# A change to a kernel

A Trainium2 kernel in raw Bass. Each change is traced through the code before it is run; then its result is given, and at the end why.

## The inputs

From the reference program:

~~~python
D_MODEL = 1024
BATCH = 1
SEQ = 512
DEPTH = 1
HEAD_DIM = 64
ATT_WIDTH = D_MODEL // 2
RWKV_WIDTH = D_MODEL - ATT_WIDTH
ATT_HEADS = ATT_WIDTH // HEAD_DIM
RWKV_HEADS = RWKV_WIDTH // HEAD_DIM
MIX_WIDTH = ATT_WIDTH + RWKV_WIDTH
DILATED_PATTERNS = ((128, 1), (512, 4), (2048, 16))
DECAY_LORA = 64
AAA_LORA = 64
GATE_LORA = 128
SHIFT_WIDTH = 3 * RWKV_WIDTH + DECAY_LORA + AAA_LORA + GATE_LORA
IN_WIDTH = 3 * ATT_WIDTH + SHIFT_WIDTH
PEER_N_KEYS = 128
PEER_N_EXPERTS = PEER_N_KEYS * PEER_N_KEYS
PEER_HEADS = 8
PEER_KEY_DIM = 256
PEER_TOPK = 16
PEER_TOKEN_BLOCK = 128
NORM_EPS = 1e-6
LNX_EPS = 64e-5
MASK_VALUE = -1e30
RET_W = 3 * D_MODEL // 8
RET_HEADS = RET_W // HEAD_DIM
HGRN_W = 3 * D_MODEL // 8
HGRN_HEADS = HGRN_W // HEAD_DIM
HGRN_DK = HEAD_DIM
GLA_W = D_MODEL // 4
GLA_HEADS = GLA_W // HEAD_DIM
GLA_DK = HEAD_DIM // 2
GLA_QK = GLA_HEADS * GLA_DK
GLA_GATE_RANK = 16
GLA_TAU = 16.0
D_MIX = RET_W + HGRN_W + GLA_W
CHUNK = 64
ROPE_BASE = 10000.0
def setup_inputs(seed=0):
    out = dict(first_inputs(seed))
    for name, value in second_inputs(seed + 1).items():
        if name != "x":
            out[name + "_2"] = value
    return out
def setup_inputs(seed=0):
    import zlib
    import numpy as np
    out = dict(_drawn_inputs(seed))
    spreads = {}
    factors = {'norm1_g': 4.017,
     'q_norm_g': 8.0,
     'k_norm_g': 8.0,
     'w_decay_up': 6.894,
     'k_k': 3.93,
     'k_a': 3.237,
     'lnx_g': 8.0,
     'lnx_b': 8.0,
     'norm2_g': 8.0,
     'peer_w_query': 3.061,
     'peer_sub_keys1': 3.006,
     'peer_sub_keys2': 3.229,
     'peer_u': 3.38,
     'peer_v': 3.004,
     'norm_mix_2': 5.812,
     'norm_ffn_2': 6.405,
     'ret_norm_2': 8.0,
     'hgrn_norm_2': 8.0,
     'gla_ba_2': 8.0,
     'gla_norm_2': 8.0,
     'router_group_b_2': 8.0,
     'router_expert_b_2': 34.868,
     'norm_final_2': 8.861}
    for name, (base, spread) in spreads.items():
        noise = np.random.default_rng([zlib.crc32(name.encode()), seed]).standard_normal(out[name].shape)
        drawn = base * np.exp(spread * noise) if base else spread * noise
        out[name] = jnp.asarray(drawn.astype(out[name].dtype))
    for name, factor in factors.items():
        out[name] = (out[name] * factor).astype(out[name].dtype)
    return out
~~~

## The kernel

This version passes the check below. Parts that the changes do not touch are left out, as marked.

~~~python
from contextlib import ExitStack
import math
import numpy as np
import concourse.bass as bass
from concourse import mybir
ALU = mybir.AluOpType
ACT = mybir.ActivationFunctionType
AX = mybir.AxisListType
F32 = mybir.dt.float32
F32R = mybir.dt.float32r
I32 = mybir.dt.int32
U32 = mybir.dt.uint32
P = 128
S = 512
TT = S // P
D = 1024
KD = D // P
# ... lines 18 to 24 left out
MOE_EXTRA = 16
MOE_PAIRS = (N_EXPERTS + MOE_EXTRA) // 2
MOE_PLAIN = N_EXPERTS - MOE_EXTRA
# ... lines 28 to 45 left out
RC = 64
# ... lines 47 to 100 left out
class Core:
    def __init__(self, nc, dram, ctx):
        self.nc, self.dram, self.ctx = nc, dram, ctx
        self.names = {}
        self.retired, self.cleared = [], []
        self.bank = [ctx.enter_context(nc.psum_tensor(f"bank{i}", [P, S], F32)) for i in range(8)]
# ... lines 107 to 110 left out
    def sems(self, ctx, *names):
        held = ExitStack()
        found = []
        for name in names:
            n = self.names[name] = self.names.get(name, 0) + 1
            found.append(held.enter_context(self.nc.semaphore(name if n == 1 else f"{name}_{n}")))
        ctx.callback(self.retire, found, held)
        return found if len(found) > 1 else found[0]
# ... lines 119 to 149 left out
RING = 3
class WeightRing:
    def __init__(self, core, items):
        self.core, self.items, self.issued = core, items, 0
        self.memory = ExitStack()
        self.slots = core.sb("weight_slots", [P, RING, KD * S], ctx=self.memory, side="right")
        self.loaded = [core.ctx.enter_context(core.nc.semaphore(f"weight_loaded{i}")) for i in range(RING)]
        self.used = core.ctx.enter_context(core.nc.semaphore("weight_used"))
    def view(self, i):
        n = self.items[i].shape[1]
        return self.slots[:, i % RING, 0:KD * n].rearrange("p (k n) -> p k n", k=KD)
# ... lines 161 to 170 stand in the diff
    return ap.unsqueeze(2).to_broadcast([ap.shape[0], ap.shape[1], n])
def tiled(ap, n):
    return ap.unsqueeze(1).to_broadcast([ap.shape[0], n, ap.shape[1]])
def allocate(core):
    nc = core.nc
    core.x = core.sb("x", [P, KD, S])
    core.vec = core.sb("vec", [P, NVEC])
    core.ident = core.sb("ident", [P, P])
    core.ones = core.sb("ones", [P, P])
    core.headones = core.sb("headones", [P, P])
    core.mod = core.sb("mod", [P, 12 * KD])
    core.gain = core.sb("gain", [P, 4 * KD])
    core.root = core.sb("root", [P, S])
    core.h_rows = nc.dram_tensor("h_rows_kept", (S, D), F32, kind="Internal").ap()
    core.x_kept = nc.dram_tensor("x_kept", (P, KD * S), F32, kind="Internal").ap()
    core.cond_kept = nc.dram_tensor("cond_kept", (1, D), F32, kind="Internal").ap()
    core.answered = nc.dram_tensor("answered", (2 * S, D), F32, kind="Internal").ap()
# ... lines 188 to 196 left out
class Modulation:
    FIRST, NEEDED, QUARTERS = 28, 16, 64
    def __init__(self, core, st):
        self.core, self.at, self.conds = core, {}, [None, core.sb("cond_2", [P, D], ctx=st)[:, :]]
        self.dotted, self.added = core.sems(st, "mod_dotted", "mod_added")
        self.parts_added, self.next = 0, 0
    def lend(self, st, first, last, slots):
        loaded = [self.core.sems(st, f"mod_loaded{i}") for i in range(len(slots))]
# ... lines 205 to 207 left out
    def load(self, sp, n):
        to, loaded, _, other = self.at[n]
        if other is not None:
            sp.wait_ge(self.dotted, 2 * (other + 1))
        sp.dma_start(to, self.core.dram["ada_rows"][n, :, :]).then_inc(loaded, 16)
# ... lines 213 to 219 left out
    def dot(self, dve, q):
        n, f = divmod(q, 2)
        rows, loaded, count, _ = self.at[n]
# ... lines 223 to 225 left out
        dve.scalar_tensor_tensor(out=row, in0=row, scalar=1.0, in1=self.conds[q // 48], op0=ALU.mult, op1=ALU.mult,
                                 accum_out=self.core.mod[:, q:q + 1]).then_inc(self.dotted, 1)
    def finish(self, dve, lo, hi, norms):
        core = self.core
        dve.wait_ge(self.dotted, hi)
        at = VEC_AT["ada_b"][0]
        dve.tensor_tensor(core.mod[:, lo:hi], core.mod[:, lo:hi], core.vec[:, at + lo:at + hi], ALU.add).then_inc(self.added, 1)
        self.parts_added += 1
        dve.wait_ge(self.added, self.parts_added)
        for j in norms:
            scale = 48 * (j // 2) + 24 * (j % 2) + 8
            g = ("norm1_g", "norm2_g", "norm_mix_2", "norm_ffn_2")[j]
            dve.scalar_tensor_tensor(out=core.gain[:, j * KD:(j + 1) * KD], in0=core.mod[:, scale:scale + KD], scalar=1.0,
                                     in1=core.col(g, 0, KD), op0=ALU.add, op1=ALU.mult).then_inc(self.added, 1)
# ... lines 240 to 252 stand in the diff
    def begin(self, sp, scaled):
        sp.wait_ge(self.kept, 16)
        sp.wait_ge(scaled, KD)
        sp.dma_start(self.cond, self.core.cond_kept.rearrange("a n -> (a n)").partition_broadcast(P)).then_inc(self.cond_loaded, 16)
    def load(self, sp, upto):
        for j in range(self.issued, min(upto, self.LAST - self.FIRST)):
            n, f = divmod(self.FIRST + j, 2)
            if j >= self.PLACES:
# ... lines 261 to 268 stand in the diff
        if c not in self.AT:
            return
        j = self.made
# ... lines 272 to 277 left out
        dve.scalar_tensor_tensor(out=row, in0=row, scalar=1.0, in1=self.cond, op0=ALU.mult, op1=ALU.mult,
                                 accum_out=self.core.mod[:, q:q + 1]).then_inc(self.dotted, 1)
    def finish(self, dve):
        core, lo, hi = self.core, self.FIRST, self.LAST
        at = VEC_AT["ada_b"][0]
        dve.wait_ge(self.dotted, hi - lo)
        dve.tensor_tensor(core.mod[:, lo:hi], core.mod[:, lo:hi], core.vec[:, at + lo:at + hi], ALU.add).then_inc(self.added, 1)
# ... lines 285 to 287 left out
def stage_first(core, zr, qk, v, h, m, bias, bias_loaded):
    nc, ring, x, bank = core.nc, core.ring, core.x, core.bank
# ... lines 290 to 303 left out
    gain, shift, rms = core.gain[:, 0:8], core.mod[:, 0:8], core.root
    with ExitStack() as st:
        r_hi, r_lo = [core.sb(n, [P, KD, S], F32R, ctx=st) for n in ("rhs_hi", "rhs_lo")]
# ... lines 307 to 321 left out
        r_upper, r_split, w_upper, w_split, chunk_used, bank_full = core.sems(
# ... lines 323 to 327 left out
        with nc.Block() as block:
# ... lines 329 to 405 left out
            def _(act):
# ... lines 407 to 413 left out
                def upper(c):
# ... lines 415 to 474 left out
            def _(dve):
# ... lines 476 to 481 left out
                def lower(c):
# ... lines 483 to 487 left out
                def shift_over(i):
                    _, at, tiles = PLAN[i]
                    for f in range(tiles):
                        u, ps = at + f, tile_bank(i, f)
# ... lines 492 to 556 left out
def stage_project(core, first, plan, rhs, only_dve=False, norm=None, root=None, router=None, ahead=None, later=None, rest=None):
    nc, ring = core.nc, core.ring
    items = tiles_of(core, first, plan)
# ... lines 560 to 565 left out
    with ExitStack() as st:
        r_hi, r_lo = [core.sb(n, [P, KD, S], F32R, ctx=st) for n in ("rhs_hi", "rhs_lo")]
        w_hi, w_lo = [core.sb(n, [P, CH, S], F32R, ctx=st) for n in ("w_hi", "w_lo")]
        r_upper, r_split, w_upper, w_split, chunk_used, act_emptied, dve_emptied = core.sems(
            st, "r_upper", "r_split", "w_upper", "w_split", "chunk_used", "act_emptied", "dve_emptied")
        low_summed, high_summed = core.sems(st, "low_rows_summed", "high_rows_summed")
        bank_full, scaled, shifted, squared, summed, logged = core.sems(st, "bank_full", "norm_scaled", "shifted", "squared", "norm_summed", "logged")
# ... lines 573 to 575 left out
        def evacuate(eng, i, mine, emptied):
            if i < len(items) - 1:
                eng.wait_ge(chunk_used, (i + 1) * KD)
            for f, rows, width, evac in items[i][1]:
                if mine(f):
                    if i == len(items) - 1:
                        eng.wait_ge(bank_full, f + 1)
                    evac(eng, core.bank[i % 2 * BANKS + f][0:rows, 0:width], f).then_inc(emptied, 1)
# ... lines 584 to 590 left out
        with nc.Block() as block:
            @block.sync
            def _(sp):
                core.clear_used(sp)
                if ahead is not None:
                    ahead.load(sp)
                    ring.load(sp, first + RING)
                    rest.keep_x(sp)
                    sp.wait_ge(r_split, KD)
                    ahead.load_restart(sp)
                if rest is not None:
# ... lines 602 to 609 stand in the diff
                if router is not None:
                    router.load(sp)
            @block.scalar
            def _(act):
                def upper(i, k):
                    c, w = i * KD + k, ring.view(first + i)
# ... lines 616 to 619 left out
                    act.activation(w_hi[:, c % CH, 0:w.shape[2]], w[:, k, :], ACT.Copy).then_inc(w_upper, 1)
                def row(k):
                    if norm is not None:
                        act.wait_ge(scaled, k + 1)
                        act.activation(rhs[:, k, :], rhs[:, k, :], ACT.Identity, bias=norm[1][:, k:k + 1]).then_inc(shifted, 1)
                        act.wait_ge(shifted, k + 1)
                    act.activation(r_hi[:, k, :], rhs[:, k, :], ACT.Copy).then_inc(r_upper, 1)
                def split(i, k):
# ... lines 628 to 642 left out
                if root is not None:
                    act.wait_ge(r_split, KD)
# ... lines 645 to 652 left out
                if router is not None:
                    act.wait_ge(r_split, KD)
# ... lines 655 to 659 left out
            def _(dve):
                def lower(i, k):
# ... lines 662 to 665 left out
                def row_lower(k):
                    dve.wait_ge(r_upper, k + 1)
                    dve.tensor_tensor(r_lo[:, k, :], rhs[:, k, :], r_hi[:, k, :].bitcast(F32), ALU.subtract).then_inc(r_split, 1)
                def split(i, k):
# ... lines 670 to 687 left out
                if root is not None:
                    for to, of in ((4, 5), (6, 7)):
                        dve.wait_ge(squared, of + 1)
                        dve.tensor_tensor(rhs[:, to, :], rhs[:, to, :], rhs[:, of, :], ALU.add).then_inc(high_summed, 1)
# ... lines 692 to 696 left out
            def _(pool):
                if root is not None:
                    pool.wait_ge(squared, 4)
                    for to, of in ((0, 1), (2, 3)):
                        pool.tensor_tensor(rhs[:, to, :], rhs[:, to, :], rhs[:, of, :], ALU.add).then_inc(low_summed, 1)
                    pool.wait_ge(low_summed, 2)
# ... lines 703 to 708 stand in the diff
            @block.tensor
            def _(pe):
                for i, (kind, tiles) in enumerate(items):
# ... lines 712 to 715 left out
                    for k in range(KD):
                        c = i * KD + k
                        if i == 0:
                            pe.wait_ge(r_split, k + 1)
                        pe.wait_ge(w_split, c + 1)
                        if k == KD - 1:
                            pe.sem_inc(ring.used, 1)
# ... lines 723 to 752 left out
def attention_bias(core, st):
    lent = core.ring.slots[:, 1:3, :].rearrange("p r n -> p (r n)")
    return ([lent[:, j * TT * S:(j + 1) * TT * S].rearrange("p (i t) -> p i t", i=TT) for j in range(BIASES)],
            core.sems(st, *[f"bias_loaded{j}" for j in range(BIASES)]))
def stage_attention(core, qk, v, att, m, bias, bias_loaded):
    nc, bank = core.nc, core.bank
# ... lines 759 to 762 left out
    with ExitStack() as st:
# ... lines 764 to 768 left out
        scored, biased, topped, raised, turned, copied, mixed, inverse, scaled, out_turned, stored, cond_kept = core.sems(
# ... lines 770 to 772 left out
        turn_bank = lambda u: bank[4 + u % 2]
        with nc.Block() as block:
# ... lines 775 to 859 left out
            def _(act):
                def copy_turned(u):
# ... lines 862 to 864 left out
                    act.activation(probT[:, u % 2, :, :], turn_bank(u)[:, :].rearrange("p (j t) -> p j t", j=TT), ACT.Copy).then_inc(copied, 1)
                def store(p):
                    act.wait_ge(out_turned, p + 1)
                    act.activation(att[:, p, :], bank[7][:, :], ACT.Copy).then_inc(stored, 1)
# ... lines 869 to 878 left out
def inputs_to_dram(inputs):
# ... lines 880 to 886 left out
    rows = lambda name: a[name][0]
    dram = {"vec": np.concatenate(cols, 1), "xT": a["x"][0].T, "positions": a["positions_2"]}
# ... lines 889 to 893 left out
        dram[name] = rows(src)
# ... lines 895 to 906 left out
    return {k: np.ascontiguousarray(v) for k, v in dram.items()}
def build(nc, dram, out):
    with ExitStack() as ctx:
        core = Core(nc, dram, ctx)
        cuts = lambda w, widths: [w[:, sum(widths[:i]):sum(widths[:i + 1])] for i in range(len(widths))]
        IN1 = [512, 512, 512, 512, 512, 512, 256]
# ... lines 913 to 922 stand in the diff
        first_block(core, 0, mixed)
        second_block(core, 13, mixed, out)
        core.give_back()
def first_block(core, first, mixed):
# ... lines 927 to 949 left out
def stage_rwkv_scan(core, zr, sig, a, kk, sel, restart, mixed, m):
    nc, bank = core.nc, core.bank
    R, K, V = 0, 4, 8
    ROUNDS, NC, NL = 8, S // RC, len(RLEVELS)
# ... lines 954 to 958 left out
    with ExitStack() as st:
# ... lines 960 to 966 left out
        lent = core.ring.slots[:, :, :].rearrange("p r (j t) -> p (r j) t", t=S)
        own = [work[:, i, :] for i in range(21)]
        lent = [lent[:, i, :] for i in range(8 * RING)]
# ... lines 970 to 973 left out
        ahat, y0, u_sb, states, gain = own[14:19]
# ... lines 975 to 1033 left out
        with nc.Block() as block:
# ... lines 1035 to 1057 left out
            def _(dve):
# ... lines 1059 to 1092 left out
                def gram(n, g):
# ... lines 1094 to 1100 left out
                    else:
                        to = (ka, m_rb[n % 2], m_rk[n % 2])[g - 2]
                        dve.tensor_tensor(units(to), out, tiled(mask_of(n, 0 if g == 2 else 1), 2 * TT), ALU.mult).then_inc(gram_out, 1)
                def level(n, l, h):
# ... lines 1105 to 1109 left out
                    to = columns(off[n % 2][l][:, h * 4 * RC:(h + 1) * 4 * RC], m, early).rearrange("p (i b) w -> p i b w", i=TT)
                    ps = compact(z_bank[h][:, 0:2 * RC], m).rearrange("p (i b) w -> p i b w", i=TT)
# ... lines 1112 to 1157 left out
                def norm(f):
# ... lines 1159 to 1207 left out
                for n in range(ROUNDS):
                    ahead = n + 1 < ROUNDS
# ... lines 1210 to 1617 left out
def stage_residual(core, first, src, gate, router=None, later=None):
    x = core.x
    def evac(half):
        def f(eng, psum, t):
            k = 4 * half + t
            return eng.scalar_tensor_tensor(out=x[:, k, :], in0=psum, scalar=gate[:, k:k + 1], in1=x[:, k, :],
                                            op0=ALU.mult, op1=ALU.add)
        return f
    stage_project(core, first, [("T", [evac(0)] * 4), ("T", [evac(1)] * 4)], src, only_dve=True, root=core.root if router is None else None, router=router, later=later)
# ... lines 1627 to 1635 left out
        self.rest = scratch[:, 0, 2 * N_KEYS:4 * N_KEYS].rearrange("p (a n) -> p a n", a=2)
# ... lines 1637 to 1748 left out
def stage_peer(core, first, mixed):
    nc, bank, x, ring = core.nc, core.bank, core.x, core.ring
    h2 = mixed
    DEPTH, AHEAD = 8, 2
    OWN, LENT = 7, 2
# ... lines 1754 to 1758 left out
    gain, shift = core.gain[:, 8:16], core.mod[:, 24:32]
# ... lines 1760 to 1764 left out
    LAST = 116
# ... lines 1766 to 1771 left out
    earlier = {n: mine[i - 1] if i else None for mine in users for i, n in enumerate(mine)}
    landed = {n: 16 * (i + 1) for mine in users for i, n in enumerate(mine)}
    with ExitStack() as st:
# ... lines 1775 to 1786 left out
        lent = ring.slots[:, (first + 2) % RING, :].rearrange("p (j d) -> p j d", j=LENT)
        rows = [own[:, j, :] for j in range(OWN)] + [lent[:, j, :] for j in range(LENT)]
        arrived = [core.ctx.enter_context(nc.semaphore(f"rows_arrived{j}")) for j in range(OWN + LENT)]
# ... lines 1790 to 1809 left out
        def shaped(u):
            kind = units[u][0]
            ps = unit_bank(u)
# ... lines 1813 to 2058 left out
def second_block(core, first, mixed, out):
    nc = core.nc
    with ExitStack() as st:
        zg = core.sb("zg", [P, 14, S], ctx=st)
        v = core.sb("v2", [P, TT, D], ctx=st)
        zt = core.sb("zt", [P, 9, S], ctx=st)
# ... lines 2065 to 2078 stand in the diff
class MixerAhead:
    HUGE = 2.0 ** 60
    TURN = 2.0 * math.pi
    C1 = 6.28125
# ... lines 2083 to 2092 stand in the diff
        self.logs = core.sb("log_decay", [P, 4, S], ctx=st)
        self.cos, self.sin = [core.sb(name, [P, S], ctx=st)[:, :] for name in ("cos", "sin")]
        self.lb = core.sb("lower_bound", [P, 3, 3], ctx=st)
        self.freq = core.sb("inv_freq", [P, 1], ctx=st)
        self.wa2 = core.sb("wa2", [16, P], ctx=st)
        self.low, self.u, self.turns, self.rot, self.restart = mixed[:, 0:3, :], mixed[:, 3:6, :], mixed[:, 5, :], mixed[:, 6, 0:P], mixed[:, 7, :]
        self.turned = [mixed[:, i, :] for i in range(6)]
        self.keys = zg[:, 3:6, :]
        (self.angles_loaded, self.wa_loaded, self.rot_loaded, self.restart_loaded, self.step_sem, self.lb_shift, self.lb_raised, self.sig_done, self.floored,
         self.u_full, self.u_biased, self.u_abs, self.u_logged, self.q_raised, self.reduced, self.turned_angle, self.logged, self.low_logged,
         self.sine_done, self.cosine_done, self.rot_full, self.rot_added) = core.sems(
# ... lines 2104 to 2106 left out
    def load(self, sp):
        dram = self.core.dram
        sp.dma_start(self.sin.bitcast(I32), dram["positions"].rearrange("a t -> (a t)").partition_broadcast(P)).then_inc(self.angles_loaded, 16)
        sp.dma_start(self.freq[:, :], dram["inv_freq"]).then_inc(self.angles_loaded, 16)
        sp.dma_start(self.wa2[:, :], dram["wa2"]).then_inc(self.wa_loaded, 16)
# ... lines 2112 to 2119 left out
    def on_scalar(self, act, c, emptied_by):
        core, zg, keys, logs, low, u = self.core, self.zg, self.keys, self.logs, self.low, self.u
# ... lines 2122 to 2134 left out
        if 29 <= c < 32:
            if c == 29:
                emptied_by(act, self.QUERIES)
            act.activation(zg[:, c - 29, :], zg[:, c - 29, :], ACT.Silu).then_inc(self.q_raised, 1)
# ... lines 2139 to 2154 left out
    def on_vector(self, dve, c, r_split, emptied_by):
        core, zg, zt, keys, logs, low, u, lb = self.core, self.zg, self.zt, self.keys, self.logs, self.low, self.u, self.lb
# ... lines 2157 to 2190 left out
        if 22 <= c < 25:
# ... lines 2192 to 2196 left out
            dve.sem_inc(self.floored, 1)
# ... lines 2198 to 2218 left out
        if 48 <= c < 51 or 54 <= c < 57:
            i = c - 48 if c < 51 else c - 51
            if i % 3 == 0:
                dve.wait_ge(self.turned_angle, 2)
                emptied_by(dve, self.ROT_QUERIES if i == 0 else self.ROT_KEYS)
            dve.tensor_tensor(self.turned[i], zt[:, i, :], sin, ALU.mult).then_inc(self.sine_done, 1)
        for i in range(6):
            if c == self.ROT_ADD[i]:
# ... lines 2227 to 2233 stand in the diff
        pool.wait_ge(self.turned_angle, 2)
        for i in range(6):
            pool.wait_ge(self.sine_done, i + 1)
            pool.tensor_tensor(self.zt[:, i, :], self.zt[:, i, :], self.cos, ALU.mult).then_inc(self.cosine_done, 1)
    def on_tensor(self, pe, c, act_emptied, n_act):
        bank = self.core.bank
        if c == 22:
            pe.wait_ge(self.wa_loaded, 16)
            pe.wait_ge(act_emptied, sum(n_act[:self.LOW_RANK + 1]))
            pe.matmul(bank[self.U_BANK][:, :], self.wa2[:, :], self.zg[0:16, 13, :], start=True, stop=True).then_inc(self.u_full, 1)
        if c == 48:
            pe.wait_ge(self.u_biased, 1)
        for i in range(6):
            if c == self.ROT_AT[i]:
                pe.wait_ge(self.sine_done, i + 1)
# ... lines 2249 to 2264 stand in the diff
        ret_total = core.sb("ret_total", [P, 3, NC], ctx=st)
        logs, restart = ahead.logs, ahead.restart
        vh = core.sb("v_heads", [P, 8, NC, HD], ctx=st)
        more = core.sb("mix_work", [P, 12, S], ctx=st)
        place = [lent[:, i * S:(i + 1) * S] for i in range(8)] + [more[:, i, :] for i in range(12)] + [core.root[:, :]]
# ... lines 2270 to 2274 left out
        keys = zg[:, 3:6, :]
        sq = [zg[:, 0, :], zg[:, 1, :], zg[:, 2, :], zg[:, 9, :], zg[:, 10, :], zg[:, 3, :], zg[:, 4, :], zg[:, 5, :]]
        ROWS = [3, 4, 5, 6, 7, 0, 1, 2]
        gates = [zg[:, 6, :], zg[:, 7, :], zg[:, 8, :], zg[:, 11, :], zg[:, 12, :], zt[:, 6, :], zt[:, 7, :], zt[:, 8, :]]
        GAINS = [("hgrn_norm_2", 0), ("hgrn_norm_2", 1), ("hgrn_norm_2", 2), ("gla_norm_2", 0), ("gla_norm_2", 1),
# ... lines 2280 to 2290 stand in the diff
        SCORES = 7 * GATED + 14
        def score_no(g, j, n=0):
            return 7 * g + j if g < GATED else 7 * GATED + 2 * j + n if g == GLA else SCORES + g - RET
        def rows_to(g):
            return g if g <= GLA else g + 1
        score_of = lambda g, n=0: score[(g + n) % 2]
        v_of = lambda g, n=0: vh[:, 3 + g + n if g <= GLA else g - RET, :, :].rearrange("p c d -> p (c d)")
# ... lines 2298 to 2302 left out
        Y_BANKS = lambda g, n: bank[5] if n else bank[7]
# ... lines 2304 to 2307 left out
        with nc.Block() as block:
            @block.sync
            def _(sp):
                core.clear_used(sp)
                def heads_of_v(first, last, sem):
                    for h in range(2):
                        for p in range(2):
                            src = v[half_rows(p), :, :].rearrange("p i (f h d) -> p i f h d", h=2, d=HD)[:, :, first:last, h, :]
                            dst = vh[half_rows(h), first:last, :, :].rearrange("q f (i p) d -> q i f p d", p=2)[:, :, :, p, :]
                            for i in range(TT):
                                sp.dma_start(dst[:, i, :, :], src[:, i, :, :]).then_inc(sem, 16)
                sp.dma_start(picks[:, :, :], core.dram["mix_picks"]).then_inc(picks_loaded, 16)
                heads_of_v(3, 8, v_first)
                sp.dma_start(within[:, :, :], core.dram["ret_within"]).then_inc(loaded, 16)
                sp.dma_start(query_decay[:, :, :], core.dram["ret_query"]).then_inc(loaded, 16)
# ... lines 2323 to 2328 stand in the diff
                sp.wait_ge(v_last, 256)
            @block.scalar
            def _(act):
                def exponents(g, l):
                    act.wait_ge(upper, NL * g + l + 1)
                    act.wait_ge(lower, NL * g + l + 1)
                    act.activation(dec[l % 3], dec[l % 3], ACT.Exp).then_inc(dec_raised, 1)
                def ends(g):
                    act.wait_ge(summed, 2 * g + 1)
                    if g >= 2:
                        act.wait_ge(stated, g - 1)
# ... lines 2340 to 2343 left out
                    act.activation(total[g % 2][:, :, 1:NC], tiled(cum[g % 2][:, 2 * RC - 1:S:RC], HD), ACT.Exp).then_inc(ends_raised, 1)
                def copy_keys(g):
# ... lines 2346 to 2352 stand in the diff
                    for n in pairs(g):
                        j = rows_to(g) + n
# ... lines 2355 to 2374 stand in the diff
                for r in range(3):
                    spread = act.activation(by_column(dec[r]), tiled(ret_total[:, r, :], HD), ACT.Copy)
# ... lines 2377 to 2382 stand in the diff
                def logs_of(j):
                    act.wait_ge(rms_full, j + 1)
                    act.activation(sq[j], bank[SQUARE_BANKS[j]][:, :], ACT.Ln, scale=1.0 / HD, bias=1e-6).then_inc(rms_logged, 1)
                def roots_of(first, last):
                    for j in range(first, last):
# ... lines 2388 to 2409 left out
            def _(dve):
                def prepare(g):
                    source = logs[:, g, :]
                    if g >= 2:
                        dve.wait_ge(lower, NL * (g - 1))
                        dve.wait_ge(upper, NL * (g - 1))
                        dve.wait_ge(ends_raised, 3 * (g - 1))
                        dve.wait_ge(ke_turned, rows_to(g - 2) + 1)
                        dve.wait_ge(stated, g - 1)
# ... lines 2419 to 2461 left out
                def merge(g, j):
                    for n in pairs(g):
# ... lines 2464 to 2472 left out
                        else:
                            m = MIX_LEVELS[j - 1]
                            ps = bank[no % 4][:, 0:S // 2].rearrange("p (u b w) -> p u b w", u=NC, w=m)
                            to = columns(score_of(g, n), m, 1).rearrange("p (u b) w -> p u b w", u=NC)
# ... lines 2477 to 2531 left out
                for r in range(3):
# ... lines 2533 to 2535 left out
                    dve.tensor_tensor(units(qe[g % 2]), units(zt[:, r, :]), tiled(query_decay[:, r, :], NC), ALU.mult).then_inc(qe_ready, 1)
# ... lines 2537 to 2539 left out
                    if g == RET:
                        dve.wait_ge(y_full, rows_to(GLA) + 2)
# ... lines 2542 to 2553 left out
            def _(pe):
                def score_products(g, j):
# ... lines 2556 to 2560 left out
                    for n in pairs(g):
# ... lines 2562 to 2564 left out
                        to = bank[no % 4]
                        for c in range(NC):
                            for h in range(2):
                                r = quarter(2 * n + h) if g == GLA else half_rows(h)
                                k, q = chunk(keys_in, c, r), chunk(queries_in, c, r)
                                if j == 0:
                                    mm = pe.matmul(chunk(to, c, half_rows(h)), k, q, start=True, stop=True)
                                else:
# ... lines 2573 to 2582 stand in the diff
                            for h in range(2):
                                if g == GLA:
                                    r = quarter(2 * n + h)
                                    mm = pe.matmul(to[half_rows(h), c * 32:c * 32 + 32], chunk(ke[g % 2], c, r), core.ident[r, r], start=True, stop=True)
# ... lines 2587 to 2590 left out
                def key_values(g):
                    pe.wait_ge(ke_copied, rows_to(g) + len(pairs(g)))
                    if g >= 1:
                        pe.wait_ge(stated, g)
                    pe.wait_ge(v_first if g < RET else v_last, 256)
                    for n in pairs(g):
                        for c in range(NC):
                            for h in range(2):
                                r = half_rows(h)
                                if g == GLA:
                                    k = keN[g % 2][r, n * 32 * NC + c * 32:n * 32 * NC + (c + 1) * 32]
                                    to = by_column(bank[6])[quarter(2 * n + h), :, c]
                                else:
                                    k, to = chunk(keN[g % 2], c, r), by_column(bank[6])[r, :, c]
                                mm = pe.matmul(to, k, chunk(v_of(g, n), c, r), start=True, stop=True)
                    mm.then_inc(kv_full, 1)
                def rows(g):
                    pe.wait_ge(stated, g + 1)
                    pe.wait_ge(qe_ready, g + 1)
                    pe.wait_ge(merged, SCORES + g - RET + 1 if g >= RET else score_no(g, NL, 1 if g == GLA else 0) + 1)
                    for n in pairs(g):
                        j = rows_to(g) + n
                        to = Y_BANKS(g, n)
                        if n == 0 and j >= 1:
                            pe.wait_ge(squared, j - (1 if g == RET else 0))
                        for c in range(NC):
                            for h in range(2):
                                r = half_rows(h)
                                pe.matmul(chunk(to, c, r), chunk(v_of(g, n), c, r), chunk(score_of(g, n), c, r), start=True, stop=c == 0)
                            for h in range(2):
                                if c >= 1:
                                    r = quarter(2 * n + h) if g == GLA else half_rows(h)
                                    mm = pe.matmul(chunk(to, c, half_rows(h)), by_column(states[g % 2])[r, :, c - 1], chunk(qe[g % 2], c, r), start=False, stop=True)
                        mm.then_inc(y_full, 1)
                def squares(j):
                    pe.wait_ge(squared, max(j, rows_to(RET) - 1) + 1)
# ... lines 2627 to 2631 left out
                def within_products(r):
                    for c in range(NC):
                        for h in range(2):
                            mm = pe.matmul(chunk(bank[r], c, half_rows(h)), chunk(zt[:, 3 + r, :], c, half_rows(h)), chunk(zt[:, r, :], c, half_rows(h)),
                                           start=True, stop=True)
                    mm.then_inc(scored, 1)
                for g in range(RET):
# ... lines 2639 to 2644 stand in the diff
                    key_values(g)
                pe.wait_ge(merged, SCORES)
                for r in range(3):
                    within_products(r)
                rows(GLA)
                turn_keys(RET)
# ... lines 2651 to 2656 left out
                pe.wait_ge(ke_copied, rows_to(RET + 1) + 1)
# ... lines 2658 to 2665 left out
class Router:
    def __init__(self, core):
        self.core = core
# ... lines 2669 to 2673 left out
        core = self.core
# ... lines 2675 to 2692 left out
        core = self.core
        self.gain, self.shift = gain, shift
# ... lines 2695 to 2703 left out
        self.earlier = core.sb("earlier", [P, P], ctx=st)
# ... lines 2705 to 2712 left out
    def load(self, sp):
        dram, loaded = self.core.dram, self.loaded
        sp.dma_start(self.w[:, :, :], dram["router_w"].rearrange("(k p) n -> p k n", p=P)).then_inc(loaded, 16)
        sp.dma_start(self.b[:, :], dram["router_b"].rearrange("a n -> (a n)").partition_broadcast(P)).then_inc(loaded, 16)
        sp.dma_start(self.iota[:, :], dram["iota16"]).then_inc(loaded, 16)
        sp.dma_start(self.earlier[:, :], dram["earlier"]).then_inc(loaded, 16)
        sp.dma_start(self.table[:, :], dram["dispatch"]).then_inc(loaded, 16)
        sp.dma_start(self.fold[:, :], dram["rw_eye"]).then_inc(loaded, 16)
        for m in range(MOE_FIRST):
            self.load_unit(sp, m, self.weights[:, m, :])
        sp.wait_ge(loaded, 96)
# ... lines 2724 to 2738 left out
        for to, of in ((0, 1), (2, 3)):
# ... lines 2740 to 2743 left out
        for n, (to, of) in enumerate(((4, 5), (6, 7))):
# ... lines 2745 to 2748 left out
    def score(self, pe, squares, x_ready, last):
        x, weighted, ones = self.core.x, self.weighted, self.sum_column
        lower, upper = self.score_bank[0:RC, :], self.score_bank[RC:P, :]
# ... lines 2752 to 2773 left out
def pair_order():
    plain, mixed = MOE_PLAIN // 2, MOE_EXTRA
    order = list(range(3))
    rest = iter(range(3, plain))
# ... lines 2778 to 2789 left out
def stage_experts(core, router, out, buf):
    nc, bank, T, N = core.nc, core.bank, MOE_T, MOE_PAIRS
    r = router
    iota, earlier, table = r.iota, r.earlier, r.table
# ... lines 2794 to 2800 left out
    def used(m):
        n, part = divmod(m, 2 * MOE_UNITS)
        return MOE_UNITS * n + part // 2 + 1
    with ExitStack() as st:
# ... lines 2805 to 2853 left out
        rows = r.weights[:, 0:TT, :].rearrange("p i (j d) -> p i j d", j=2)
# ... lines 2855 to 3244 left out
    dram = {k[3:]: nc.dram_tensor(k, a.shape, mybir.dt.from_np(a.dtype), kind="ExternalInput").ap() for k, a in arrays.items()}
# ... lines 3246 to 3249 left out
~~~

## The check

Each version is built for the chip and then run in the instruction-level simulator with its race detector on. The run must end, and the outputs must be finite and agree with the reference within bounds. A version can fail by a data race, a semaphore race, a deadlock, NaN or inf, wrong values, a read of memory that it has not written, or a refusal by the build. The simulator fills memory that was never written with NaN and refuses most reads of bytes that still belong to an earlier tile. The race detector takes semaphore waits and drains, with what follows from them, as order. Queue order serves between TensorE's matmuls and transposes, except in the row-tile case below; on another engine it does not order a compute instruction's write after an earlier compute instruction's read, whatever the distance. It also counts as data races, when nothing orders them, two engines on one PSUM bank and 32-partition quadrant, reads included; two matmuls from different row tiles of one tiling mode into one bank and quadrant; and two Pool instructions in which different Q7 cores both read or both write the same 16 partitions, the cores being counted from each operand's start partition. A wait on an engine's compute instruction covers its earlier compute instructions. Most reads of SBUF or PSUM bytes last written under another tensor's name are refused, padding included.

## Change 1, to the kernel above

~~~diff
--- before.py
+++ after.py
@@ -161,10 +161,12 @@
     def load(self, sp, upto):
         while self.issued < min(upto, len(self.items)):
             i = self.issued
+            self.issued += 1
+            if self.items[i] is None:
+                continue
             if i >= RING:
                 sp.wait_ge(self.used, i - RING + 1)
             sp.dma_start(self.view(i), self.items[i].rearrange("(k p) n -> p k n", p=P)).then_inc(self.loaded[i % RING], 16)
-            self.issued += 1
     def arrived(self, pe, i):
         pe.wait_ge(self.loaded[i % RING], 16 * (i // RING + 1))
 def repeat(ap, n):
@@ -240,13 +242,14 @@
             self.parts_added += 1
 class LaterModulation:
     FIRST, LAST, PLACES = 64, 96, 3
-    AT = list(range(14, 78, 2))
+    AT = [14 + 13 * j // 8 for j in range(32)]
     def __init__(self, core, st):
         self.core, self.made = core, 0
         flat_x = core.x[:, :, :].rearrange("p k t -> p (k t)")
         self.x, self.rows, self.cond = flat_x, [flat_x[:, i * D:i * D + D] for i in range(self.PLACES)], flat_x[:, self.PLACES * D:(self.PLACES + 1) * D]
         self.kept, self.back, self.cond_loaded, self.dotted, self.added = core.sems(st, "x_kept", "x_back", "cond_loaded", "later_dotted", "later_added")
         self.loaded = core.sems(st, *[f"later_loaded{i}" for i in range(self.PLACES)])
+        self.rejoined = core.sems(st, "rows_rejoined")
         self.issued = 0
     def keep_x(self, sp):
         sp.dma_start(self.core.x_kept, self.x).then_inc(self.kept, 16)
@@ -261,8 +264,12 @@
                 sp.wait_ge(self.dotted, j - self.PLACES + 1)
             sp.dma_start(self.rows[j % self.PLACES], self.core.dram["ada_rows"][n, :, f * D:f * D + D]).then_inc(self.loaded[j % self.PLACES], 16)
             self.issued = j + 1
+    def rejoin(self, pool, upper, lower, split):
+        pool.wait_ge(split, KD)
+        pool.wait_ge(self.dotted, self.LAST - self.FIRST)
+        for k in range(KD):
+            pool.tensor_tensor(self.core.x[:, k, :], upper[:, k, :].bitcast(F32), lower[:, k, :].bitcast(F32), ALU.add).then_inc(self.rejoined, 1)
     def return_x(self, sp):
-        sp.wait_ge(self.dotted, self.LAST - self.FIRST)
         sp.dma_start(self.x, self.core.x_kept).then_inc(self.back, 16)
         sp.wait_ge(self.back, 16)
     def dots(self, dve, c):
@@ -602,8 +609,7 @@
                     rest.begin(sp, scaled)
                     for i in range(len(plan)):
                         ring.load(sp, first + RING + i + 1)
-                        rest.load(sp, 4 * i + 4)
-                    rest.return_x(sp)
+                        rest.load(sp, 5 * i + 5)
                 ring.load(sp, first + len(plan) + RING)
                 if ahead is not None:
                     ahead.all_loaded(sp)
@@ -703,6 +709,8 @@
                     pool.tensor_tensor(rhs[:, 0, :], rhs[:, 0, :], rhs[:, 2, :], ALU.add).then_inc(low_summed, 1)
                 if ahead is not None:
                     ahead.on_pool(pool)
+                if rest is not None:
+                    rest.rejoin(pool, r_hi, r_lo, r_split)
                 if router is not None:
                     router.clear_columns(pool)
                     router.sum_rows(pool, rhs, squared)
@@ -913,10 +921,10 @@
         IN1_ORDER = [0, 1, 6, 3, 4, 5, 2]
         in1 = cuts(dram["w_in"], IN1)
         IN2 = [384] * 8 + [256, 256, 272]
-        IN2_ORDER = [5, 10, 4, 2, 0, 1, 6, 9, 8, 3, 7]
+        IN2_ORDER = [5, 10, 4, 2, 0, 1, 6, 8, 9, 3, 7]
         in2 = cuts(dram["w_in2"], IN2)
         core.ring = WeightRing(core, [in1[i] for i in IN1_ORDER] + cuts(dram["w_out"], [512] * 2)
-                               + cuts(dram["w_query"], [512] * 4) + [in2[i] for i in IN2_ORDER]
+                               + cuts(dram["w_query"], [512] * 4) + [in2[i] for i in IN2_ORDER] + [None]
                                + cuts(dram["w_out2"], [512] * 2))
         allocate(core)
         mixed = core.sb("mixed", [P, KD, S])
@@ -2065,14 +2073,16 @@
         into = lambda z, at, n: ("T", [copy_to(lambda f: z[:, at + f, :])] * n)
         rows = lambda at, n: ("N", copy_to(lambda t: v[:, t, at:at + n]))
         plan = [into(zg, 3, 3), ("T", [copy_to(lambda f: zg[:, 11 + f, :])] * 2 + [copy_to(lambda f: zg[0:16, 13, :])]), into(zg, 0, 3),
-                rows(0, 384), into(zt, 0, 3), into(zt, 3, 3), rows(384, 384), rows(768, 256), into(zg, 9, 2), into(zt, 6, 3), into(zg, 6, 3)]
+                rows(0, 384), into(zt, 0, 3), into(zt, 3, 3), rows(384, 384), into(zg, 9, 2), rows(768, 256)]
+        gate_tiles = [zt[:, 6 + f, :] for f in range(3)] + [zg[:, 6 + f, :] for f in range(3)]
+        rest = LaterModulation(core, st)
         ahead = MixerAhead(core, st, zt, zg, mixed)
-        stage_project(core, first, plan, mixed, norm=(core.gain[:, 16:24], core.mod[:, 48:56]), ahead=ahead, rest=LaterModulation(core, st))
-        stage_mixer(core, zt, zg, v, mixed, core.ring.slots[:, (first + len(plan) - 1) % RING, :], ahead)
+        stage_project(core, first, plan, mixed, norm=(core.gain[:, 16:24], core.mod[:, 48:56]), ahead=ahead, rest=rest)
+        stage_mixer(core, zt, zg, v, mixed, core.ring.slots[:, (first + len(plan) - 1) % RING, :], ahead, first + len(plan), gate_tiles, rest)
     with ExitStack() as st:
         router = Router(core)
         router.allocate(st, core.gain[:, 24:32], core.mod[:, 72:80])
-        stage_residual(core, first + 11, mixed, core.mod[:, 64:72], router)
+        stage_residual(core, first + 12, mixed, core.mod[:, 64:72], router)
         core.ring.memory.close()
         router.experts_semaphores()
         stage_experts(core, router, out, mixed)
@@ -2083,10 +2093,10 @@
     C2 = 0.0019350051879882812
     C3 = TURN - C1 - C2
     MAGIC = 12582912.0
-    KEYS, LOW_RANK, QUERIES, ROT_QUERIES, ROT_KEYS, GLA_QUERIES = 0, 1, 2, 4, 5, 8
-    ROT_AT = [64, 65, 68, 69, 72, 78]
-    ROT_BANK = [2, 3, 2, 3, 7, 7]
-    ROT_ADD = [69, 70, 73, 74, 77, 83]
+    KEYS, LOW_RANK, QUERIES, ROT_QUERIES, ROT_KEYS, GLA_QUERIES = 0, 1, 2, 4, 5, 7
+    ROT_AT = [57, 58, 61, 62, 65, 66]
+    ROT_BANK = [6, 7, 6, 7, 6, 7]
+    ROT_ADD = [62, 63, 66, 67, 70, 71]
     U_BANK = 3
     def __init__(self, core, st, zt, zg, mixed):
         self.core, self.zt, self.zg = core, zt, zg
@@ -2227,7 +2237,7 @@
                 dve.wait_ge(self.rot_full, i + 1)
                 dve.wait_ge(self.cosine_done, i + 1)
                 dve.tensor_tensor(zt[:, i, :], core.bank[self.ROT_BANK[i]][:, :], zt[:, i, :], ALU.add).then_inc(self.rot_added, 1)
-        if c == 79:
+        if c == 71:
             emptied_by(dve, self.GLA_QUERIES)
             step(dve.tensor_scalar(zg[:, 9, :], zg[:, 9, :], 32 ** -0.5, None, ALU.mult))
     def on_pool(self, pool):
@@ -2249,16 +2259,22 @@
                 if i == 0:
                     pe.wait_ge(self.rot_loaded, 16)
                 if i >= 2:
-                    pe.wait_ge(self.rot_added, i - 1 if i < 5 else 5)
+                    pe.wait_ge(self.rot_added, i - 1)
                 pe.matmul(bank[self.ROT_BANK[i]][:, :], self.rot[:, :], self.turned[i], start=True, stop=True).then_inc(self.rot_full, 1)
-        if c == 80:
-            pe.wait_ge(self.rot_added, 4)
 def flat(ap):
     return ap.rearrange("p a t -> p (a t)")
-def stage_mixer(core, zt, zg, v, mixed, lent, ahead):
+def stage_mixer(core, zt, zg, v, mixed, lent, ahead, first, gate_tiles, rest):
     nc, bank = core.nc, core.bank
     NC, NL = S // RC, len(MIX_LEVELS)
     GATED, GLA, RET, UNITS = 3, 3, 4, 7
+    ring = core.ring
+    GATES, ITEM = len(gate_tiles), len(gate_tiles) // 2
+    gate_bank = lambda u: bank[4 + u % 2]
+    turn_bank = lambda g, n: bank[6] if g < GLA else bank[4 + n] if g < RET else bank[3]
+    gate_begin = lambda g, j: min(14 * g + 2 * j if g < GLA else 14 * GLA + j, GATES * KD)
+    gate_steps = lambda g, j: range(gate_begin(g, j), gate_begin(g, j + 1))
+    last_slot = {n // KD: 7 * g + j for g in range(RET) for j in range(7) for n in gate_steps(g, j)}
+    assert len(last_slot) == GATES and gate_begin(GLA, 7) == GATES * KD
     with ExitStack() as st:
         picks = core.sb("mix_picks", [P, 1 + NL, RC], U32, ctx=st)
         within, query_decay, key_decay = [core.sb(name, [P, 3, RC], ctx=st) for name in ("ret_within", "ret_query", "ret_key")]
@@ -2280,11 +2296,11 @@
                  ("ret_norm_2", 0), ("ret_norm_2", 1), ("ret_norm_2", 2)]
         (loaded, v_first, v_last, zeroed, gates_raised, summed, upper, lower, dec_raised, ends_raised, q_ready, k_ready, qe_ready, ke_ready,
          scored, merged, ke_turned, ke_copied, kv_full, stated, y_full, y_copied, squared, rms_full, rms_logged, rms_raised, scaled, gated,
-         totals_spread, picks_loaded) = core.sems(
+         totals_spread, picks_loaded, gate_full, gate_copied) = core.sems(
             st, "mix_loaded", "v_first", "v_last", "mix_zeroed", "gates_raised", "mix_summed", "upper_halves", "lower_halves",
             "dec_raised", "ends_raised", "q_ready", "k_ready", "qe_ready", "ke_ready", "scored", "merged", "ke_turned", "ke_copied", "kv_full",
             "stated", "mix_y_full", "mix_y_copied", "mix_squared", "rms_full", "rms_logged", "rms_raised", "mix_scaled", "mix_gated",
-            "totals_spread", "picks_loaded")
+            "totals_spread", "picks_loaded", "gate_full", "gate_copied")
         q_of = lambda g: zg[:, g, :] if g < GATED else zg[:, 9, :]
         k_of = lambda g: keys[:, g, :] if g < GATED else zg[:, 10, :]
         pairs = lambda g: range(2) if g == GLA else range(1)
@@ -2323,6 +2339,9 @@
                 sp.dma_start(key_decay[:, :, :], core.dram["ret_key"]).then_inc(loaded, 16)
                 sp.dma_start(ret_total[:, :, :], core.dram["ret_total"]).then_inc(loaded, 16)
                 heads_of_v(0, 3, v_last)
+                ring.load(sp, first + 5)
+                sp.wait_ge(gate_full, GATES)
+                rest.return_x(sp)
                 sp.wait_ge(picks_loaded, 16)
                 sp.wait_ge(loaded, 64)
                 sp.wait_ge(v_first, 256)
@@ -2346,7 +2365,7 @@
                     for n in pairs(g):
                         width = NC * (32 if g == GLA else HD)
                         act.wait_ge(ke_turned, rows_to(g) + n + 1)
-                        ps = bank[3 if g >= RET else 4 + n]
+                        ps = turn_bank(g, n)
                         to = keN[g % 2]
                         act.activation(to[:, n * width:(n + 1) * width], ps[:, 0:width], ACT.Copy).then_inc(ke_copied, 1)
                 def copy_rows(g):
@@ -2355,20 +2374,30 @@
                         act.wait_ge(y_full, j + 1)
                         act.activation(mixed[:, ROWS[j], :], Y_BANKS(g, n)[:, :], ACT.Copy).then_inc(y_copied, 1)
                         act.activation(sq[j], Y_BANKS(g, n)[:, :], ACT.Square).then_inc(squared, 1)
+                def copy_gates(after, upto):
+                    for u in range(GATES):
+                        if after < last_slot[u] <= upto:
+                            act.wait_ge(gate_full, u + 1)
+                            if u % ITEM == ITEM - 1:
+                                act.sem_inc(ring.used, 1)
+                            act.activation(gate_tiles[u], gate_bank(u)[:, :], ACT.Copy).then_inc(gate_copied, 1)
                 for l in range(3):
                     exponents(0, l)
                 for g in range(RET):
                     ends(g)
                     for l in range(3, NL):
                         exponents(g, l)
+                    copy_gates(7 * g - 1, 7 * g + 1)
                     if g >= 1:
                         copy_rows(g - 1)
                     if g + 1 < RET:
                         exponents(g + 1, 0)
                         exponents(g + 1, 1)
+                    copy_gates(7 * g + 1, 7 * g + 5)
                     copy_keys(g)
                     if g + 1 < RET:
                         exponents(g + 1, 2)
+                    copy_gates(7 * g + 5, 7 * g + 6)
                 act.wait_ge(q_ready, NL * RET)
                 act.wait_ge(k_ready, NL * RET)
                 act.wait_ge(loaded, 64)
@@ -2377,6 +2406,7 @@
                 spread.then_inc(totals_spread, 1)
                 copy_rows(GLA)
                 copy_keys(RET)
+                act.wait_ge(gate_copied, GATES)
                 act.activation(zg[:, 6:9, :], zg[:, 6:9, :], ACT.Silu).then_inc(gates_raised, 1)
                 act.activation(zg[:, 11:13, :], zg[:, 11:13, :], ACT.Silu).then_inc(gates_raised, 1)
                 act.activation(zt[:, 6:9, :], zt[:, 6:9, :], ACT.Silu).then_inc(gates_raised, 1)
@@ -2573,10 +2603,28 @@
                                     out = to[half_rows(h), c * RC // 2:(c + 1) * RC // 2].rearrange("p (b w) -> p b w", w=m)
                                     mm = pe.matmul(out, k, columns(q, m, 1), start=True, stop=True)
                         mm.then_inc(scored, 1)
+                def gate_products(g, j):
+                    for n in gate_steps(g, j):
+                        u, k = divmod(n, KD)
+                        if k == 0 and u % ITEM == 0:
+                            ring.arrived(pe, first + u // ITEM)
+                        if k == 0 and u >= 2:
+                            pe.wait_ge(gate_copied, u - 1)
+                        if u == 0:
+                            pe.wait_ge(rest.rejoined, k + 1)
+                        f = u % ITEM
+                        mm = pe.matmul(gate_bank(u)[:, :], ring.view(first + u // ITEM)[:, k, f * P:f * P + P], core.x[:, k, :],
+                                       start=k == 0, stop=k == KD - 1)
+                        if k == KD - 1:
+                            mm.then_inc(gate_full, 1)
                 def turn_keys(g):
+                    if g == GLA:
+                        pe.wait_ge(gate_copied, GATES)
+                    if 1 <= g < GLA:
+                        pe.wait_ge(stated, g)
                     pe.wait_ge(ke_ready, g + 1)
                     for n in pairs(g):
-                        to = bank[3 if g >= RET else 4 + n]
+                        to = turn_bank(g, n)
                         if 1 <= g < RET:
                             pe.wait_ge(ke_copied, g)
                         for c in range(NC):
@@ -2639,6 +2687,7 @@
                     after = 1 if g == GLA else 3
                     for j in range(NL + 1):
                         score_products(g, j)
+                        gate_products(g, j)
                         if g >= 1 and j == after:
                             rows(g - 1)
                     turn_keys(g)
~~~

### Trace

1. Hunks in order.
   - `WeightRing.load`: `issued` moves up, and a `None` item is skipped.
   - `LaterModulation`: new `AT`; new semaphore `rejoined`; Pool method `rejoin` writes `core.x`; `return_x` loses its `dotted` wait.
   - `stage_project`: `rest.load(sp, 5 * i + 5)`, no `return_x`, and a Pool call to `rejoin`.
   - `build`: `IN2_ORDER` swaps 8 and 9; a `None` item goes before `w_out2`.
   - `second_block`: the plan shrinks from 11 items to 9; `gate_tiles`; the residual starts at `first + 12`.
   - `MixerAhead`: rotation steps and banks (now 6, 7); GLA scaling at c = 71; the PE wait at c = 80 is removed.
   - `stage_mixer`: gate matmuls into banks 4/5; key turns of g < 3 go to bank 6; ACT copies; SP loads and `return_x`.

2. Ring indices. Items number 7 + 2 + 4 + 11 + 1 + 2 = 27, with `first` = 13. The plan takes items 13..21, the gates 22 and 23, `None` is 24, and `w_out2` is 25 and 26 = `first + 12`. Slots: 22→1, 23→2, 25→1, 26→2. The mixer's `lent` slot is (13 + 9 − 1) % 3 = 0, where item 24 would land; it is skipped, so nothing loads over it. Do the counts survive the skip? `arrived(25)` wants 16·9 = 144 on slot 1; items 1, 4, ..., 25 are nine loads. Item 26 on slot 2 is likewise the ninth. Slot 0 has no later item.

3. `IN2_ORDER`: positions 7 and 8 are now in2[8] (256) and in2[9] (256), matched by `into(zg, 9, 2)` and `rows(768, 256)`. Positions 9 and 10 are in2[3] and in2[7], formerly `into(zt, 6, 3)` and `into(zg, 6, 3)`; `gate_tiles` has zt 6..8, then zg 6..8. Contents match.

4. Dots and SP order in the project. `AT` gives 14, 15, 17, 18, ..., 64: 32 distinct values below 72. Trip i loads item 16 + i after `used` ≥ 14 + i (PE c = 8i + 7), then rows up to 5i + 4, whose last wait is for dot 5i + 1. Trip 0 waits for dot 1, at c = 15. Trip 4 waits for dot 21, at c = 48. Trip 6 reaches row 31, waiting for dot 28, at c = 59.
   Can SP hold a weight too late? Item 17 + i follows dot 5i + 1 and is first needed at c = 32 + 8i: 15 against 32, and 48 against 64. Can a dot wait on its own ring load? Dot 5i runs at 14 + 8i + i//8 and needs PE c = 8i + 7, which is earlier. No cycle.

5. `rejoin`. Pool waits `split` ≥ 8 and `dotted` ≥ 32, then writes `core.x[:, k, :]` from `r_hi` and `r_lo`. Could the x bytes still be in use? Rows and cond are last read by the dots, which `dotted` covers; row DMAs reach the dots through `loaded`; `keep_x` was waited on by `begin` (`kept`, 16) before any row load, as was `scaled`. All are ordered before Pool. All operands are SBUF, 128 partitions, so each Q7 core stays on its own 16. `r_hi` and `r_lo` live until the stage's `st` closes. The sum restores the normalized rows to about fp32.

6. Rotation. At c = 57 and 58 item 7 uses banks 4 and 5; at c = 61..66 items 7 and 8 use 4, 5 and 0..3 (U_BANK 3 beside a three-tile item fits BANKS = 4). Banks 6 and 7 were last used by items 5 and 3; the PE wait for an item's banks at its start is in left-out lines. Each ADD is still 5 steps after its AT; i ≥ 2 waits `rot_added` i − 1, so PE 61 awaits DVE 62, the one-step lead the old 68/69 had. The removed c = 80 wait guarded bank 2 for item 10, which has left the project. GLA scaling at 71 is again the last step of the item after GLA_QUERIES (7), as 79 was for item 8.

7. Gate arithmetic. `gate_begin` runs 0, 2, ..., 14 for g = 0; 14..28; 28..42; then 42..48 one at a time, and g = 3, j = 7 gives min(49, 48) = 48, so the assert holds. `last_slot`: u = 0→3, 1→7, 2→11, 3→15, 4→19, 5→26. `copy_gates` windows: slot 3 in (1,5], 7 in (6,8], 11 in (8,12], 15 in (13,15], 19 in (15,19], 26 in (22,26]. Each occurs once, in order.

8. Deadlock between PE and ACT? u = 2 starts at g = 1, j = 1 and waits for copy 1, made in g = 0 before `copy_keys(0)`. u = 3 starts at g = 1, j = 5 and needs copy 2, which ACT makes after `gate_full` 2 (g = 1, j = 0) and before `copy_rows(0)`. u = 4 (g = 2, j = 2) needs copy 3, from the g = 1 window. u = 5 (g = 2, j = 6) needs copy 4, made first in g = 2. `turn_keys(GLA)` needs copy 6, which ACT makes before `copy_keys(3)`; ahead of it `copy_rows(2)` is fed at g = 3, j = 1. No cycle on the printed lines.

9. PSUM. Banks 4/5 alternate, and reuse waits `gate_copied` u − 1. Does interleaving with score groups spoil accumulation? The Trainium skill's PSUM page says a first-matmul flag clears only its own bank's bits; scores use banks 0..3, y bank 7, keys bank 6. In bank 6, turn g waits `stated` g (kv of g − 1 read); `rows(g - 1)` already waited for that, so it adds no block. `key_values(g)` waits for ACT's `ke_copied`. GLA turns return to 4/5 only after all six gate copies.

10. Gate operands and release. `core.x` and the ring view are both fp32 with a 512-column output, one bank. PE waits `rejoined` k + 1 during u = 0; the semaphore belongs to `second_block`'s `st`, so it is not retired at the mixer's `clear_used`. `used` is 22 after the project; ACT raises it to 23 after `gate_full` 3 and 24 after `gate_full` 6, which is what items 25 and 26 wait for.

11. `return_x` follows `gate_full` ≥ 6, so every PE read of x is complete; `dotted` is implied through `rejoined`. SP blocks there only after all mixer input DMAs are issued. `Silu` on zg 6..8 and zt 6..8 follows `gate_copied` 6. Queue order would not suffice on its own, and that wait supplies it.

12. Weighing. The riskiest access is the mixer's load of items 25 and 26 over weights PE has been reading, closed by `act.wait_ge(gate_full, u + 1)` before `act.sem_inc(ring.used, 1)`. Next is the bank 6 sharing, closed by `pe.wait_ge(stated, g)`. What remains is unprinted: step-numbered work in `MixerAhead`, and the last project item now being of kind "N". Nothing printed fails, so the forecast is a pass.

Verdict before the run: it passes the check (chance of passing: 77 in 100).

### Result

The version passed the check. It also gave the right result on a Trainium2 chip.

## Why change 1 passed

A near version failed with a data race:

~~~text
PsumBankConflict: PSUM bank conflict (core 0): Activation READ(bank5) and the earlier PE WRITE(bank5) both use PSUM bank 5, partitions 0-31, and nothing orders them: the earlier instruction is PE instruction #7409 and engine Activation is only synchronized with PE instructions through #7389.
Prior Instruction I-24816 :  PE Matmult out=[dt.float32@bank5_set+256:[[512, 128], [1, 256]]] in=[dt.float32@x_set+1792:[[4096, 128], [1, 256]], dt.float32@weight_slots_set+5248:[[12288, 128], [1, 128]]] start_tensor_calc=False stop_tensor_calc=False tile_size=(128, 128) tile_position=(0, 0) 
[cut]
~~~

From that version to this one (the hunks that bear on the fault; 2 others are left out):

~~~diff
--- before.py
+++ after.py
@@ -2269,9 +2269,10 @@
     GATED, GLA, RET, UNITS = 3, 3, 4, 7
     ring = core.ring
-    GATE_BANK, GATES, WIDTH, ITEM = bank[5], 2 * len(gate_tiles), S // 2, len(gate_tiles)
-    gate_begin = lambda g, j: min(4 * 7 * g + 4 * j if g < GLA else 4 * 7 * GLA + 2 * j, GATES * KD)
+    GATES, ITEM = len(gate_tiles), len(gate_tiles) // 2
+    gate_bank = lambda u: bank[4 + u % 2]
+    turn_bank = lambda g, n: bank[6] if g < GLA else bank[4 + n] if g < RET else bank[3]
+    gate_begin = lambda g, j: min(14 * g + 2 * j if g < GLA else 14 * GLA + j, GATES * KD)
     gate_steps = lambda g, j: range(gate_begin(g, j), gate_begin(g, j + 1))
     last_slot = {n // KD: 7 * g + j for g in range(RET) for j in range(7) for n in gate_steps(g, j)}
-    gate_half = lambda u: slice(u % 2 * WIDTH, u % 2 * WIDTH + WIDTH)
     assert len(last_slot) == GATES and gate_begin(GLA, 7) == GATES * KD
     with ExitStack() as st:
@@ -2380,5 +2381,5 @@
                             if u % ITEM == ITEM - 1:
                                 act.sem_inc(ring.used, 1)
-                            act.activation(gate_tiles[u // 2][:, gate_half(u)], GATE_BANK[:, gate_half(u)], ACT.Copy).then_inc(gate_copied, 1)
+                            act.activation(gate_tiles[u], gate_bank(u)[:, :], ACT.Copy).then_inc(gate_copied, 1)
                 for l in range(3):
                     exponents(0, l)
@@ -2612,6 +2613,6 @@
                         if u == 0:
                             pe.wait_ge(rest.rejoined, k + 1)
-                        f = u // 2 % 3
-                        mm = pe.matmul(GATE_BANK[:, gate_half(u)], ring.view(first + u // ITEM)[:, k, f * P:f * P + P], core.x[:, k, gate_half(u)],
+                        f = u % ITEM
+                        mm = pe.matmul(gate_bank(u)[:, :], ring.view(first + u // ITEM)[:, k, f * P:f * P + P], core.x[:, k, :],
                                        start=k == 0, stop=k == KD - 1)
                         if k == KD - 1:
~~~

The easiest place to break is an accumulator that PE fills while ACT empties the previous one. `gate_bank = lambda u: bank[4 + u % 2]` puts neighbouring tiles in different banks. `pe.wait_ge(gate_copied, u - 1)`, taken at u ≥ 2, holds tile u until tile u − 2 has been copied out of the same bank: tile 2 needs copy 1, tile 5 needs copy 4.

The near version kept two 256-column halves in `GATE_BANK = bank[5]`. Its message shows PE writing bank 5 at column 256, from `x_set+1792` (3·512 + 256, so k = 3, upper half) and `weight_slots_set+5248` (4096 + 3·384, so slot 1, f = 0). That is tile u = 1, which has no copy wait. The Activation read is likely the copy of tile 0's lower half; the message does not name it.

The deciding rule is in the check's text and in the Trainium skill's PSUM page: two engines conflict by bank and quadrant, so disjoint columns do not help. Bank 4 became free because `turn_bank` sends the key turns of g < 3 to bank 6.

The trace in hindsight. The forecast was right. Step 9 decided it: "Banks 4/5 alternate, and reuse waits `gate_copied` u − 1", supported by the tile and window counts of steps 7 and 8, which recount correctly (last slots 3, 7, 11, 15, 19, 26). Step 2 has a slip: `first + 12` is 25, the first of the two `w_out2` items, not 26; its slots and counts still hold. Step 12 ranked the weight-slot load and bank 6 as riskiest, whereas the near run failed in the gate bank that step 9 had already closed. Step 6 rested on left-out lines for the PE waits at an item's start, and step 12 left open the unprinted `MixerAhead` work and the last item's kind "N"; the passing run settles these for the simulator, and the chip's right result agrees.

To carry over. When a change interleaves PE accumulation with ACT evacuation, check that the tile being written and the tile being read lie in different PSUM banks, or that a wait separates them; separate column halves of one bank do not suffice.
